# Sparse MoE path: expert activations laid out in 32-partition bands and transposed on VectorE into a double-buffered actT, replacing the TensorE transpose

A Trainium2 kernel in raw Bass, reviewed for correctness before it was run.

## The reference

~~~python
import math
import jax, jax.numpy as jnp
from jax import lax
import numpy as np
D_MODEL = 1024
BATCH = 1
SEQ = 256
DEPTH = 1
DEC_BATCH = 8
DEC_SEQ = 8
PAST_LEN = 2048
PAGE_SIZE = 128
SSD_INNER = 2 * D_MODEL
SSD_HEAD_DIM = 64
SSD_HEADS = SSD_INNER // SSD_HEAD_DIM
SSD_STATE = 128
SSD_GROUPS = 4
SSD_HPG = SSD_HEADS // SSD_GROUPS
CONV_K = 4
CONV_DIM = SSD_INNER + 2 * SSD_GROUPS * SSD_STATE
SSD_CHUNK = 128
GLA_HEADS = 4
GLA_KEY_DIM = D_MODEL // 2
GLA_VAL_DIM = D_MODEL
GLA_DK = GLA_KEY_DIM // GLA_HEADS
GLA_DV = GLA_VAL_DIM // GLA_HEADS
GLA_GATE_RANK = 16
GLA_TAU = 16.0
GLA_CHUNK = 64
N_EXPERTS = 16
N_EXPERT_GROUPS = 4
EXPERTS_PER_GROUP = N_EXPERTS // N_EXPERT_GROUPS
TOP_K = 2
EXPERT_FF = D_MODEL // 2
EPS = 1e-6
IN_SIZES = (SSD_INNER, CONV_DIM, SSD_HEADS, GLA_KEY_DIM, GLA_KEY_DIM, GLA_VAL_DIM, GLA_VAL_DIM,
            GLA_GATE_RANK, D_MODEL, D_MODEL)
IN_DIM = sum(IN_SIZES)
IN_OFFSETS = tuple(int(o) for o in np.cumsum(IN_SIZES)[:-1])
kernel_name = "hybrid_ssd_gla_moe_adaln_step"
def rms_norm(x, w):
    xf = x.astype(jnp.float32)
    y = xf * lax.rsqrt(jnp.mean(xf * xf, axis=-1, keepdims=True) + EPS)
    return (y * w.astype(jnp.float32)).astype(x.dtype)
def chunk_major(a, chunk):
    bt, s = a.shape[:2]
    nc = -(-s // chunk)
    pad = nc * chunk - s
    a = jnp.pad(a, [(0, 0), (0, pad)] + [(0, 0)] * (a.ndim - 2))
    return a.reshape((bt, nc, chunk) + a.shape[2:]).swapaxes(0, 1)
def unchunk(a, s):
    nc, bt, chunk = a.shape[:3]
    return a.swapaxes(0, 1).reshape((bt, nc * chunk) + a.shape[3:])[:, :s]
def causal_conv(u, buf, w, b):
    s = u.shape[1]
    full = jnp.concatenate([buf.astype(u.dtype), u], axis=1)
    out = b + full[:, 0:s] * w[0]
    for i in range(1, CONV_K):
        out = out + full[:, i:i + s] * w[i]
    return out, full[:, -(CONV_K - 1):]
def ssd_chunked(x, dt, a, bm, cm, state0):
    s = x.shape[1]
    chunk = min(SSD_CHUNK, s)
    f32 = jnp.float32
    mask = jnp.tril(jnp.ones((chunk, chunk), dtype=bool))
    xs = (chunk_major(x.astype(f32), chunk), chunk_major(dt.astype(f32), chunk),
          chunk_major(bm.astype(f32), chunk), chunk_major(cm.astype(f32), chunk))
    def body(state, inp):
        xc, dtc, bc, cc = inp
        cs = jnp.cumsum(dtc * a, axis=1)
        seg = cs[:, :, None, :] - cs[:, None, :, :]
        decay = jnp.exp(jnp.where(mask[None, :, :, None], seg, -jnp.inf))
        cb = jnp.repeat(jnp.einsum('bign,bjgn->bijg', cc, bc), SSD_HPG, axis=-1)
        xdt = xc * dtc[..., None]
        y = jnp.einsum('bijh,bjhp->bihp', cb * decay, xdt)
        ch = jnp.repeat(cc, SSD_HPG, axis=2)
        y = y + jnp.einsum('bihn,bhpn->bihp', ch, state) * jnp.exp(cs)[..., None]
        bh = jnp.repeat(bc, SSD_HPG, axis=2) * jnp.exp(cs[:, -1:, :] - cs)[..., None]
        state = state * jnp.exp(cs[:, -1, :])[:, :, None, None] + jnp.einsum('bjhn,bjhp->bhpn', bh, xdt)
        return state, y
    state, ys = lax.scan(body, state0.astype(f32), xs)
    return unchunk(ys, s), state
def gla_chunked(q, k, v, lg, state0):
    s = q.shape[1]
    chunk = min(GLA_CHUNK, s)
    f32 = jnp.float32
    mask = jnp.tril(jnp.ones((chunk, chunk), dtype=bool))
    xs = (chunk_major(q.astype(f32), chunk), chunk_major(k.astype(f32), chunk),
          chunk_major(v.astype(f32), chunk), chunk_major(lg.astype(f32), chunk))
    def body(state, inp):
        qc, kc, vc, gc = inp
        g = jnp.cumsum(gc, axis=1)
        seg = g[:, :, None] - g[:, None, :]
        decay = jnp.exp(jnp.where(mask[None, :, :, None, None], seg, -jnp.inf))
        att = jnp.einsum('bihk,bjhk,bijhk->bijh', qc, kc, decay)
        o = jnp.einsum('bijh,bjhv->bihv', att, vc)
        o = o + jnp.einsum('bihk,bhkv->bihv', qc * jnp.exp(g), state)
        kd = kc * jnp.exp(g[:, -1:] - g)
        state = state * jnp.exp(g[:, -1])[..., None] + jnp.einsum('bjhk,bjhv->bhkv', kd, vc)
        return state, o
    state, os_ = lax.scan(body, state0.astype(f32), xs)
    return unchunk(os_, s), state
def route(h, w_router, router_bias):
    t = h.shape[0]
    scores = jax.nn.sigmoid(h.astype(jnp.float32) @ w_router.astype(jnp.float32))
    biased = scores + router_bias.astype(jnp.float32)
    grp = biased.reshape(t, N_EXPERT_GROUPS, EXPERTS_PER_GROUP)
    grp_score = lax.top_k(grp, TOP_K)[0].sum(-1)
    best = jnp.argmax(grp_score, axis=-1)
    gmask = jnp.repeat(jnp.arange(N_EXPERT_GROUPS)[None, :] == best[:, None], EXPERTS_PER_GROUP, axis=-1)
    _, idx = lax.top_k(jnp.where(gmask, biased, -jnp.inf), TOP_K)
    w = jnp.take_along_axis(scores, idx, axis=-1)
    w = w / jnp.sum(w, axis=-1, keepdims=True)
    return jnp.sum(jax.nn.one_hot(idx, N_EXPERTS, dtype=jnp.float32) * w[..., None], axis=1)
def moe_ffn(h, comb, wg, wu, wd):
    out = jnp.zeros_like(h)
    for e in range(N_EXPERTS):
        ye = (jax.nn.silu(h @ wg[e]) * (h @ wu[e])) @ wd[e]
        out = out + comb[:, e:e + 1].astype(h.dtype) * ye
    return out
def layer_fwd(x, c, conv_buf, ssm_state, gla_state, p, w_router, router_bias):
    bt, s, _ = x.shape
    f32 = jnp.float32
    mod = (jax.nn.silu(c) @ p['w_ada'] + p['b_ada'])[:, None, :]
    sh1, sc1, g1, sh2, sc2, g2 = jnp.split(mod, 6, axis=-1)
    h = rms_norm(x, p['norm1_w']) * (1 + sc1) + sh1
    z, xbc, dt, q, k, v, r, glr, ga, gb = jnp.split(h @ p['w_in'], IN_OFFSETS, axis=-1)
    xbc, conv_new = causal_conv(xbc, conv_buf, p['conv_w'], p['conv_b'])
    xbc = jax.nn.silu(xbc)
    xs, bm, cm = jnp.split(xbc, [SSD_INNER, SSD_INNER + SSD_GROUPS * SSD_STATE], axis=-1)
    xs = xs.reshape(bt, s, SSD_HEADS, SSD_HEAD_DIM)
    bm = bm.reshape(bt, s, SSD_GROUPS, SSD_STATE)
    cm = cm.reshape(bt, s, SSD_GROUPS, SSD_STATE)
    dtp = jax.nn.softplus(dt.astype(f32) + p['dt_bias'].astype(f32))
    a = -jnp.exp(p['a_log'].astype(f32))
    y_ssd, ssm_new = ssd_chunked(xs, dtp, a, bm, cm, ssm_state)
    y_ssd = y_ssd + p['d_skip'].astype(f32)[:, None] * xs.astype(f32)
    y_ssd = y_ssd.reshape(bt, s, SSD_INNER).astype(x.dtype) * jax.nn.silu(z)
    y_ssd = rms_norm(y_ssd.reshape(bt, s, SSD_GROUPS, SSD_INNER // SSD_GROUPS),
                     p['ssd_norm_w'].reshape(SSD_GROUPS, SSD_INNER // SSD_GROUPS))
    branch_a = y_ssd.reshape(bt, s, SSD_INNER) @ p['w_ssd_br']
    q = q.reshape(bt, s, GLA_HEADS, GLA_DK) * (GLA_DK ** -0.5)
    k = k.reshape(bt, s, GLA_HEADS, GLA_DK)
    v = v.reshape(bt, s, GLA_HEADS, GLA_DV)
    lg = jax.nn.log_sigmoid((glr @ p['gla_gate_up'] + p['gla_gate_b']).astype(f32)) / GLA_TAU
    lg = lg.reshape(bt, s, GLA_HEADS, GLA_DK)
    o, gla_new = gla_chunked(q, k, v, lg, gla_state)
    o = rms_norm(o.astype(x.dtype), p['gla_norm_w'])
    o = o.reshape(bt, s, GLA_VAL_DIM) * jax.nn.silu(r)
    branch_b = o @ p['w_gla_br']
    gate_a = jax.nn.sigmoid(ga + p['merge_b'][:D_MODEL])
    gate_b = jax.nn.sigmoid(gb + p['merge_b'][D_MODEL:])
    mixed = (gate_a * branch_a + gate_b * branch_b) @ p['w_out']
    x = x + g1 * mixed
    h2 = (rms_norm(x, p['norm2_w']) * (1 + sc2) + sh2).reshape(bt * s, D_MODEL)
    comb = route(h2, w_router, router_bias)
    y_moe = moe_ffn(h2, comb, p['w_exp_gate'], p['w_exp_up'], p['w_exp_down']).reshape(bt, s, D_MODEL)
    x = x + g2 * y_moe
    return x, conv_new, ssm_new.astype(x.dtype), gla_new.astype(x.dtype)
def setup_inputs(seed: int = 0) -> dict:
    key = jax.random.key(seed)
    ks = iter(jax.random.split(key, 40))
    nrm = lambda shape, scale: jax.random.normal(next(ks), shape, jnp.float32) * scale
    dt0 = jnp.exp(jax.random.uniform(next(ks), (DEPTH, SSD_HEADS), jnp.float32)
                  * (math.log(0.1) - math.log(0.001)) + math.log(0.001))
    return {
        "x_prompt": nrm((BATCH, SEQ, D_MODEL), 1.0),
        "x_sample": nrm((DEC_BATCH, DEC_SEQ, D_MODEL), 1.0),
        "c_prompt": nrm((BATCH, D_MODEL), 1.0),
        "c_sample": nrm((DEC_BATCH, D_MODEL), 1.0),
        "state_conv": nrm((DEPTH, DEC_BATCH, CONV_K - 1, CONV_DIM), 1.0),
        "state_ssm": nrm((DEPTH, DEC_BATCH, SSD_HEADS, SSD_HEAD_DIM, SSD_STATE), 0.1),
        "state_gla": nrm((DEPTH, DEC_BATCH, GLA_HEADS, GLA_DK, GLA_DV), 0.1),
        "w_ada": nrm((DEPTH, D_MODEL, 6 * D_MODEL), 0.3 * D_MODEL ** -0.5),
        "b_ada": nrm((DEPTH, 6 * D_MODEL), 0.02),
        "norm1_w": 1.0 + nrm((DEPTH, D_MODEL), 0.02),
        "w_in": nrm((DEPTH, D_MODEL, IN_DIM), D_MODEL ** -0.5),
        "conv_w": nrm((DEPTH, CONV_K, CONV_DIM), 0.5),
        "conv_b": nrm((DEPTH, CONV_DIM), 0.02),
        "dt_bias": dt0 + jnp.log(-jnp.expm1(-dt0)),
        "a_log": jnp.log(jax.random.uniform(next(ks), (DEPTH, SSD_HEADS), jnp.float32, 1.0, 16.0)),
        "d_skip": 1.0 + nrm((DEPTH, SSD_HEADS), 0.1),
        "ssd_norm_w": 1.0 + nrm((DEPTH, SSD_INNER), 0.02),
        "w_ssd_br": nrm((DEPTH, SSD_INNER, D_MODEL), SSD_INNER ** -0.5),
        "gla_gate_up": nrm((DEPTH, GLA_GATE_RANK, GLA_KEY_DIM), GLA_GATE_RANK ** -0.5),
        "gla_gate_b": nrm((DEPTH, GLA_KEY_DIM), 0.1),
        "gla_norm_w": 1.0 + nrm((DEPTH, GLA_DV), 0.02),
        "w_gla_br": nrm((DEPTH, GLA_VAL_DIM, D_MODEL), GLA_VAL_DIM ** -0.5),
        "merge_b": nrm((DEPTH, 2 * D_MODEL), 0.02),
        "w_out": nrm((DEPTH, D_MODEL, D_MODEL), D_MODEL ** -0.5),
        "norm2_w": 1.0 + nrm((DEPTH, D_MODEL), 0.02),
        "w_router": nrm((D_MODEL, N_EXPERTS), D_MODEL ** -0.5),
        "router_bias": nrm((N_EXPERTS,), 0.01),
        "w_exp_gate": nrm((DEPTH, N_EXPERTS, D_MODEL, EXPERT_FF), D_MODEL ** -0.5),
        "w_exp_up": nrm((DEPTH, N_EXPERTS, D_MODEL, EXPERT_FF), D_MODEL ** -0.5),
        "w_exp_down": nrm((DEPTH, N_EXPERTS, EXPERT_FF, D_MODEL), EXPERT_FF ** -0.5),
        "final_norm_w": 1.0 + nrm((D_MODEL,), 0.02),
    }
def reference(x_prompt, x_sample, c_prompt, c_sample, state_conv, state_ssm, state_gla,
              w_ada, b_ada, norm1_w, w_in, conv_w, conv_b, dt_bias, a_log, d_skip, ssd_norm_w,
              w_ssd_br, gla_gate_up, gla_gate_b, gla_norm_w, w_gla_br, merge_b, w_out, norm2_w,
              w_router, router_bias, w_exp_gate, w_exp_up, w_exp_down, final_norm_w):
    bp = x_prompt.shape[0]
    dt_ = x_prompt.dtype
    xp, xs = x_prompt, x_sample
    conv_p, ssm_p, gla_p, conv_s, ssm_s, gla_s = [], [], [], [], [], []
    for l in range(DEPTH):
        p = dict(w_ada=w_ada[l], b_ada=b_ada[l], norm1_w=norm1_w[l], w_in=w_in[l], conv_w=conv_w[l],
                 conv_b=conv_b[l], dt_bias=dt_bias[l], a_log=a_log[l], d_skip=d_skip[l],
                 ssd_norm_w=ssd_norm_w[l], w_ssd_br=w_ssd_br[l], gla_gate_up=gla_gate_up[l],
                 gla_gate_b=gla_gate_b[l], gla_norm_w=gla_norm_w[l], w_gla_br=w_gla_br[l],
                 merge_b=merge_b[l], w_out=w_out[l], norm2_w=norm2_w[l], w_exp_gate=w_exp_gate[l],
                 w_exp_up=w_exp_up[l], w_exp_down=w_exp_down[l])
        zc = jnp.zeros((bp, CONV_K - 1, CONV_DIM), dt_)
        zs = jnp.zeros((bp, SSD_HEADS, SSD_HEAD_DIM, SSD_STATE), dt_)
        zg = jnp.zeros((bp, GLA_HEADS, GLA_DK, GLA_DV), dt_)
        xp, cp, sp, gp = layer_fwd(xp, c_prompt, zc, zs, zg, p, w_router, router_bias)
        xs, cs_, ss, gs = layer_fwd(xs, c_sample, state_conv[l], state_ssm[l], state_gla[l], p, w_router, router_bias)
        conv_p.append(cp); ssm_p.append(sp); gla_p.append(gp)
        conv_s.append(cs_); ssm_s.append(ss); gla_s.append(gs)
    y_prompt = rms_norm(xp, final_norm_w)
    y_sample = rms_norm(xs, final_norm_w)
    return (y_prompt, y_sample, jnp.stack(conv_p), jnp.stack(ssm_p), jnp.stack(gla_p),
            jnp.stack(conv_s), jnp.stack(ssm_s), jnp.stack(gla_s))
_drawn_inputs = setup_inputs
def setup_inputs(seed=0):
    import zlib
    import numpy as np
    out = dict(_drawn_inputs(seed))
    spreads = {}
    factors = {'d_skip': 8.0,
     'ssd_norm_w': 8.0,
     'gla_norm_w': 8.0,
     'merge_b': 8.0,
     'norm2_w': 4.352,
     'router_bias': 3.61,
     'final_norm_w': 2.762}
    for name, (base, spread) in spreads.items():
        noise = np.random.default_rng([zlib.crc32(name.encode()), seed]).standard_normal(out[name].shape)
        drawn = base * np.exp(spread * noise) if base else spread * noise
        out[name] = __import__('jax').numpy.asarray(drawn.astype(out[name].dtype))
    for name, factor in factors.items():
        out[name] = (out[name] * factor).astype(out[name].dtype)
    return out
~~~

## The kernel before

This version passed the check below.

Parts that the change does not touch are left out, as marked.

~~~python
from contextlib import ExitStack
import numpy as np
import concourse.bass as bass
from concourse import mybir
ALU = mybir.AluOpType
ACT = mybir.ActivationFunctionType
AX = mybir.AxisListType
F32 = mybir.dt.float32
U8 = mybir.dt.uint8
P = 128
D = 1024
KT = D // P
NP_, NS, ST = 256, 8, 8
NSAMP = NS * ST
T = NP_ + NSAMP
NSEQ = 1 + NS
QUAD = 32
HEADS, HD, NSTATE, GROUPS = 32, 64, 128, 4
PAIRS = HEADS // 2
PPG = PAIRS // GROUPS
GH, GDK, GDV = 4, 128, 256
RANK = 16
CONVK = 4
NX, NBC = 16, 8
NCONV = NX + NBC
E, EG, EPG = 16, 4, 4
EPS = 1e-6
TOP = 2
CAP = 96
ROUNDS = 2
STEP_PAIRS = [0, 2, 1, 3]
XROWS = TOP * T
TAU = 16.0
R = 6
CH = 2048
NEG = -3.0e38
LEVELS = [1, 256, 128, 64, 32, 16, 8, 4, 2]
NL = len(LEVELS)
MASKED = LEVELS[2:]
EXTW = CONVK - 1 + NP_ + NS * (CONVK - 1 + ST)
S0 = CONVK - 1 + NP_
SW = CONVK - 1 + ST
V_ADA, V_N1, V_N2, V_FIN, V_CB, V_SSDN, V_MRG = 0, 48, 56, 64, 72, 96, 112
V_CW, V_GB, V_GN, V_DS = 128, 224, 228, 230
NV = V_DS + PAIRS
C_ONE = 0
C_EPS = C_ONE + P
C_QS = C_EPS + 1
C_ID = C_QS + NSEQ
C_U = C_ID + P
C_R = C_U + P
C_RS = C_R + P
C_US = C_RS + T
C_USD = C_US + P
C_RSS = C_USD + NSAMP
C_SEL = C_RSS + P
C_SEQ = C_SEL + 2 * NSAMP
C_SEQS = C_SEQ + ROUNDS * 2
C_M2 = C_SEQS + NS
C_PR = C_M2 + 2
C_YR = C_PR + 16 + 4
C_QE = C_YR + E
NC = C_QE + E
W_Z, W_X, W_B, W_C, W_DT, W_Q, W_K, W_V, W_R, W_GLR, W_GA, W_GB = (
    0, 2048, 4096, 4608, 5120, 5152, 5664, 6176, 7200, 8224, 8240, 9264)
def weight_order():
# ... lines 67 to 77 left out
    for e in range(E):
        out += [("gate", e, 0), ("gate", e, 1), ("up", e, 0), ("up", e, 1)]
        if e:
            out += [("down", e - 1, 0), ("down", e - 1, 1)]
    return out + [("down", E - 1, 0), ("down", E - 1, 1)]
ORDER = weight_order()
C_P1 = 8
KEPT = 2
KEPT_SLOTS = [(C_P1 + i) % 6 for i in range(KEPT)]
C_P2 = C_P1 + 8
C_P3 = C_P2 + 32
C_GB = C_P3 + 12
C_GLA = C_GB + 4
C_SSD = C_GLA + 4
C_OUT = C_SSD + 8
C_MOE = C_OUT + 4
N_CHUNK = len(ORDER)
F_SLOT = [5, 9, 14, 18]
N2 = 32
ROUTER_OS = 26
ROUTER_LOGITS = 2
DISPATCH_IDX = 7
DISPATCH_META = 11
DISPATCH_STEPS = 16
SHIFT_QUAD = [0, 1, 2, 3, 1, 2]
TURNS = [(0, 0), (1, 0), (2, 0), (0, 1), (1, 1), (2, 1)]
# ... lines 104 to 106 left out
AHEAD = 3
BLOCKS = CAP // QUAD
WIDE = BLOCKS * P
LEAD = R - 2
def build(nc, d):
    ctx = ExitStack()
    with ctx:
        def sb(name, shape, dt=F32):
            return ctx.enter_context(nc.sbuf_tensor(name, shape, dt))
        def sem(name):
            return ctx.enter_context(nc.semaphore(name))
# ... lines 118 to 150 left out
        G_SIZE = 9900
        G = sb("G", [P, G_SIZE])
        adaS = sb("adaS", [P, 2, 256])
        ada0 = G[:, 0:1024].rearrange("p (b c) -> p b c", b=4)
        class Carve:
            def __init__(self, region, width):
                self.region, self.width, self.at = region, width, 0
            def take(self, *dims, part=P):
                n = int(np.prod(dims))
                a = self.region[0:part, self.at:self.at + n]
                self.at += n
                assert self.at <= self.width, (self.at, self.width)
# ... lines 163 to 193 left out
        L = ssd.take(4, T).rearrange("p (b a) t -> p b a t", b=2)
# ... lines 195 to 206 left out
        EB = prc.take(NS, HEADS)
# ... lines 208 to 233 left out
        gsc = moe.take(3, EG)
        geq = moe.take(3, EG)
        gone = moe.take(3, EG)
        mx = moe.take(3, 1)
        mx2 = moe.take(3, 1)
        mb = moe.take(3, E)
        eq = moe.take(3, E)
        o12 = moe.take(6, E)
        o1, o2 = o12[:, 0:3], o12[:, 3:6]
        os_ = moe.take(4, E)
        pos = moe.take(3, 3 * E)
        comb = pos[:, 2]
        picks = moe.take(3, 3 * E)
        sel = moe.take(TOP, 9)
        cnt = moe.take(E)
        cin = moe.take(E)
        mf = moe.take(E + 1)
        meta = sb("meta", [P, E + 1], mybir.dt.int32)
        idx = sb("idx", [P, TOP, 6], mybir.dt.uint32)
        wr = sb("wr", [P, KT, QUAD])
        rb = sb("rb", [P, E])
        combB = xsF
        hT = regA[:, 2560:5632].rearrange("p (a c) -> p a c", a=3)
        xsf = xsF[:, :, :].rearrange("p k t -> p (k t)")
        y2 = xsf[:, 0:3072].rearrange("p (a c) -> p a c", a=3)
        oF_ = oF[:, :, :].rearrange("p k t -> p (k t)")
        heS = xsf.rearrange("p (k r) -> p k r", k=KT)
        heF = oF_[:, 0:2 * KT * CAP].rearrange("p (b k c) -> p b k c", b=2, k=KT)
        hF_ = hF[:, :, :].rearrange("p k t -> p (k t)")
        yE = hF_[:, 0:2 * 2 * WIDE].rearrange("p (v c) -> p v c", v=2)
        actT = hF_[:, 4 * WIDE:5 * WIDE].rearrange("p (k c) -> p k c", k=BLOCKS)
        xs01 = hF_[:, 0:2 * D].rearrange("p (a c) -> p a c", a=2)
        bcf = bcF[:, :, :].rearrange("p k t -> p (k t)")
        sgt = regA[:, 2560:2560 + 4 * T].rearrange("p (k t) -> p k t", t=T)
        actF = oF_[:, 0:8 * T].rearrange("p (b k t) -> p b k t", b=2, t=T)
        sgE = oF_[:, 16 * CAP:16 * CAP + WIDE]
        actE = oF_[:, 16 * CAP + WIDE:16 * CAP + 2 * WIDE]
        kept = [rF[:, :, :].rearrange("p k t -> p (k t)")[:, 0:CH], bcf[:, 0:CH]]
        extra = [bcf[:, 0:CH], bp[:, 0:CH], rF[:, :, :].rearrange("p k t -> p (k t)")[:, 0:CH]]
        def rows_at(at):
            return xsFw[:, bass.ds(at, NX * T)].rearrange("p (k r) -> p k r", k=KT)[:, :, 0:CAP]
        yacc = zF[:, 0:KT, :]
        x2 = zF[:, 0:KT, :]
        osq = regA[:, 0:KT * T].rearrange("p (k t) -> p k t", t=T)
        rsg = gF
        def ps(name):
            return ctx.enter_context(nc.psum_tensor(name, [P, 512], F32))
        pj = [ps("pjA"), ps("pjB")]
        states = ctx.enter_context(nc.psum_tensor("states", [P, 4, 512], F32))
        b = [ps("bank0"), states[:, 0, :], states[:, 1, :], states[:, 2, :], ps("bank4"), states[:, 3, :]]
        upd = [b[1], b[2], b[3], b[5]]
        ident = cst[:, C_ID:C_ID + P]
        upper = cst[:, C_U:C_U + P]
        after = cst[:, C_R:C_R + P]
        ones = cst[:, C_ONE:C_ONE + P]
        reset = cst[:, C_RS:C_RS + T]
        upper_s = cst[:, C_US:C_US + P]
        upper_d = cst[:, C_USD:C_USD + NSAMP]
        after_s = cst[:, C_RSS:C_RSS + P]
        pick = cst[:, C_SEL:C_SEL + 2 * NSAMP].rearrange("p (a t) -> p a t", a=2)
        seq4 = cst[0:NSAMP, C_SEQ:C_SEQ + ROUNDS * 2]
# ... lines 295 to 302 left out
        TT = [(0, P, P), (P, 2 * P, P), (NP_, T, NSAMP)]
# ... lines 304 to 367 left out
        s_cbc = sem("s_cbc")
        s_rd = sem("s_rd")
        s_ys = sem("s_ys")
        s_xt = sem("s_xt")
# ... lines 372 to 427 left out
        s_hea = sem("s_hea")
        s_hev = sem("s_hev")
        s_esg = sem("s_esg")
        s_eac = sem("s_eac")
        s_eya = sem("s_eya")
        s_eyv = sem("s_eyv")
# ... lines 434 to 449 left out
        def few(eng):
            eng.wait_ge(s_dsp, DISPATCH_META)
            return eng.value_load(meta[0:1, E:E + 1], min_val=0, max_val=T) <= CAP
        def moe_chunk(eng, e, j, back=0):
            if isinstance(e, int):
# ... lines 455 to 464 left out
        def moe_index(e, j):
            if j < 4:
                return 6 * e - 2 + j if e else j
            return 6 * e + (4 if e < E - 1 else 0) + j
        def moe_used(eng, e, j, back=0):
            if isinstance(e, int):
                eng.wait_ge(s_used, C_MOE + moe_index(e - back, j) + 1)
# ... lines 472 to 507 left out
        def _(sp):
# ... lines 509 to 524 left out
            def ssd_in(q):
                if q >= 2:
                    sp.wait_ge(s_rd, GH + q - 1)
                    sp.wait_ge(s_sm, q - 1)
                else:
# ... lines 530 to 643 left out
            with sp.If(few(sp)):
# ... lines 645 to 648 left out
                def y_out(e, back, v):
# ... lines 650 to 656 left out
                    sp.wait_ge(s_eyv, n + 1)
                    sp.dma_start(rows[:, 0:2 * WIDE], yE[0:CAP, v]).then_inc(s_yd[v], 16)
                    sp.dma_start(rows[:, 2 * WIDE:D].rearrange("(b i) c -> i b c", b=BLOCKS),
                                 yE[CAP:P, v].rearrange("p (b c) -> p b c", b=BLOCKS)).then_inc(s_yd[v], 16)
                def one(e, v):
                    refills(e)
# ... lines 663 to 684 left out
        def _(pe):
# ... lines 686 to 731 left out
            opened = [pj[0], pj[1], b[0], b[1]]
            def part(i, tiles):
                pe.wait_ge(s_h, i + 1)
                pe.wait_ge(s_mp, i + 1)
# ... lines 736 to 787 left out
            def level(j):
# ... lines 789 to 799 left out
                if size == 256:
                    pe.matmul(bank[:, 0:P], left[:, 0:P], right[:, P:2 * P], start=True, stop=True).then_inc(s_gp, 1)
                    return
                for c0, c1, rows in TT[:3 if size <= ST else 2]:
# ... lines 804 to 814 left out
            def gla_read(hd):
# ... lines 816 to 818 left out
                for c in range(4):
                    mm = pe.matmul(b[4][QUAD * c:QUAD * c + QUAD, :], qg[:, 2 * ST * c:2 * ST * c + QUAD],
                                   sgi[:, 2 * c:2 * c + 2, :].rearrange("p a c -> p (a c)"), start=True, stop=True,
                                   tile_position=(0, QUAD * c))
                mm.then_inc(s_rd, 1)
            def gla_o(hd):
                a = att[:, hd % 2, :]
# ... lines 826 to 976 left out
            def state_read(q):
# ... lines 978 to 986 left out
                for c, (c0, win) in enumerate(windows(bcFw, 4 + g)):
                    mm = pe.matmul(b[1][c0:c0 + QUAD, 0:2 * P], win,
                                   sn[:, q % 2, 2 * c:2 * c + 2, :].rearrange("p a c -> p (a c)"),
                                   start=True, stop=True, tile_position=(0, c0))
                mm.then_inc(s_rd, 1)
            x_turn(0)
            for q in range(PAIRS):
# ... lines 994 to 1001 left out
                pe.wait_ge(s_xdd, 3 * q + 2)
                pe.matmul(b[0][:, 3 * P:4 * P], bT[:, 0, g * P:g * P + P], xd[:, 2, :], start=True, stop=False)
                pe.matmul(b[0][:, 3 * P:4 * P], bT[:, 1, g * P:g * P + P], xd[:, 1, :],
                          start=False, stop=True).then_inc(s_pf, 1)
                if q:
                    pe.wait_ge(s_yv, 3 * q - 1)
# ... lines 1008 to 1015 left out
                for j in range(2):
                    pe.matmul(b[4][:, NP_:T], yS[:, q % 2, j, :], pick[:, j, :], start=False, stop=True,
                              skip_group_check=True)
                pe.matmul(b[4][:, T:T + P], xd[:, 0, :], cbm[:, g % 2, T:T + P], start=True, stop=True).then_inc(s_y, 1)
                pe.wait_ge(s_xdd, 3 * q + 3)
# ... lines 1021 to 1025 left out
                for c in range(4):
                    rows = slice(QUAD * c, QUAD * c + QUAD)
                    mm = pe.matmul(upd[c][:, 0:2 * P], bT[rows, 2, g * P:g * P + P],
                                   xd[rows, 3:5, :].rearrange("p a c -> p (a c)"), start=True, stop=True,
                                   tile_position=(QUAD * c, 0))
                mm.then_inc(s_sn, 1)
                if q + 1 < PAIRS:
# ... lines 1033 to 1037 left out
            def y_sums():
                pe.wait_ge(s_sa, PAIRS)
                pe.wait_ge(s_pfc, PAIRS)
                for g in range(GROUPS):
                    pe.wait_ge(s_ysm, 2 * GROUPS + g + 1)
                    pe.matmul(b[g][:, 0:T], ones, zF[:, 4 * g, :], start=True, stop=True).then_inc(s_yss, 1)
            def tile(w, half, src, k0, first, last):
                for k in range(KT):
                    mm = pe.matmul(pj[half][:, 0:T], w[:, k, half * P:half * P + P], src[:, k0 + k, :],
                                   start=(first and k == 0), stop=(last and k == KT - 1), skip_group_check=True)
                mm.then_inc(s_used if half else s_first, 1)
            pe.wait_ge(s_ev, 80)
# ... lines 1050 to 1060 left out
            for k in range(KT):
                q = k % 4 * QUAD
                mm = pe.matmul(b[0][q:q + QUAD, 0:NSEQ], wr[:, k, :], mod[:, 24 + k, :], start=(k < 4), stop=(k >= 4),
                               tile_position=(0, q), skip_group_check=True)
            mm.then_inc(s_rtq, 1)
            pe.wait_ge(s_ynv, 6 + KT)
# ... lines 1067 to 1075 left out
            def square_sum(t):
                pe.wait_ge(s_sq, t + 1)
                mm = pe.matmul(b[0][:, 0:T], ones, rs4[:, 2 + t % 2, :], start=(t == 0), stop=(t == KT - 1),
                               skip_group_check=True)
                mm.then_inc(s_nss, 1)
            def router(ks):
                for k in ks:
                    pe.wait_ge(s_hk, 2 * k + 2)
                    q = k % 4 * QUAD
                    mm = pe.matmul(b[1][q:q + QUAD, 0:T], wr[:, k, :], hF[:, k, :], start=(k < 4), stop=(k >= 4),
                                   tile_position=(0, q), skip_group_check=True)
                return mm
            turn_bank = [b[3], pj[0], pj[1], b[4], b[5], b[0]]
            def turn_u(n):
                t, half = TURNS[n]
                c0, c1, rows = TT[t]
                for k in range(4):
                    pe.matmul(turn_bank[n][0:rows, k * P:k * P + P], hF[:, 4 * half + k, c0:c1], ident,
                              start=(k == 0), stop=False, skip_group_check=True)
            def shift_rows():
                flat_mod = mod[:, :, :].rearrange("p a q -> p (a q)")
                for k in range(KT):
                    at = (24 + k) * NSEQ
                    for q in range(4):
                        mm = pe.matmul(b[4 + k // 4][QUAD * q:QUAD * q + QUAD, k % 4 * P:k % 4 * P + P],
                                       flat_mod[:, at:at + QUAD], ident, start=True, stop=True, tile_position=(0, QUAD * q))
                mm.then_inc(s_ht, 1)
            def turn_shift(n):
# ... lines 1104 to 1107 left out
                pe.matmul(turn_bank[n][0:rows, :], left, shR[q:q + left.shape[0], 512 * half:512 * half + 512],
                          start=False, stop=True, tile_position=(q, 0), skip_group_check=True).then_inc(s_ht, 1)
            pe.wait_ge(s_mxv, 24)
            for c in range(4):
# ... lines 1112 to 1130 left out
            for t, (c0, c1, rows) in enumerate(TT):
                mm = pe.matmul(b[0][0:rows, t:t + 1], rst[:, c0:c1], ident[:, 0:1], start=True, stop=True)
            mm.then_inc(s_rtp, 1)
            pe.wait_ge(s_rqc, 1)
# ... lines 1135 to 1155 left out
            for t in range(1, 4):
                mm = pe.matmul(ranks[:, t * E:], ones, flat_os[:, 0:(4 - t) * E], start=False, stop=True,
                               skip_group_check=True)
            mm.then_inc(s_rank, 1)
            pe.wait_ge(s_htc, 6)
            pe.wait_ge(s_gsx, 1)
            for n in range(12):
                if n >= 4:
                    pe.wait_ge(s_tmc, n - 3)
                bank = (b[4], b[5], pj[0], pj[1])[n % 4]
                for k in range(4):
                    f = 4 * (n % 2) + k
                    if n < 6:
                        c0, c1, rows = TT[n // 2]
                        mm = pe.transpose(bank[0:rows, k * P:k * P + P], x2[:, f, c0:c1], ident)
                    elif n < 10:
                        col = vec[:, V_FIN + f:V_FIN + f + 1] if n < 8 else mod[:, 40 + f, 0:1]
                        mm = pe.matmul(bank[:, k * P:k * P + P], col.to_broadcast([P, P]), ident, start=True, stop=True)
                    else:
                        mm = pe.transpose(bank[0:NSAMP, k * P:k * P + P], gsx[:, f, :], ident)
                mm.then_inc(s_tm, 1)
            def turn_tokens(t):
                pe.wait_ge(s_xe[0] if t == 0 else s_xe[1], 32 if t == 0 else 48)
                if t:
                    pe.wait_ge(s_htc, 6 + t)
                    pe.wait_ge(s_hev, t)
                src = xs01[:, t, :] if t < 2 else hT[:, t - 2, :]
                for k in range(KT):
                    mm = pe.transpose(b[k // 4][:, (k % 4) * P:(k % 4 + 1) * P], src[:, k * P:(k + 1) * P], ident)
                mm.then_inc(s_xt2, 1)
            def tiled(bank, rows, w, first, last):
                for c in range(BLOCKS):
                    pe.matmul(bank[CAP:P, c * P:(c + 1) * P], rows(c, True), w[:, WIDE:512],
                              start=first and c == 0, stop=last, tile_position=(0, CAP), skip_group_check=True)
                for c in range(BLOCKS):
                    mm = pe.matmul(bank[QUAD * c:QUAD * c + QUAD, 0:WIDE], rows(c, False), w[:, 0:WIDE],
                                   start=first, stop=last, tile_position=(0, QUAD * c), skip_group_check=True)
                return mm
            def gate_up(e, v):
                he = heS[:, :, 0:CAP] if isinstance(e, int) and e == 0 else heF[:, v]
                for part, used in ((0, s_esg), (1, s_eac)):
                    if not (isinstance(e, int) and e == 0):
                        pe.wait_ge(used, e)
                    for half in range(2):
                        w = moe_chunk(pe, e, 2 * part + half)
                        for k in range(4):
                            mm = tiled(b[2 + part], lambda c, tail: he[:, 4 * half + k, QUAD * c:QUAD * c + QUAD],
                                       w[:, k, :], half + k == 0, half == 1 and k == 3)
                        mm.then_inc(s_used, 1)
            def down(e, back):
                pe.wait_ge(s_hev, XROWS // P + e - back + 1)
                for h in range(2):
                    w = moe_chunk(pe, e, 4 + h, back)
                    if not (isinstance(e, int) and e == back):
                        pe.wait_ge(s_eyv if h else s_eya, e - back)
                    for k in range(4):
                        mm = tiled(pj[h], lambda c, tail: actT[:, k, QUAD * c:QUAD * c + QUAD] if k < BLOCKS
                                   else actT[:, c, CAP:P], w[:, k, :], k == 0, k == 3)
                    mm.then_inc(s_used, 1)
            def turn_act(e):
                pe.wait_ge(s_eac, e + 1)
                for k in range(BLOCKS):
                    mm = pe.transpose(b[4][:, k * P:(k + 1) * P], actE[:, k * P:(k + 1) * P], ident)
                mm.then_inc(s_rd, 1)
            with pe.If(few(pe)):
                pe.wait_ge(s_tmc, 12)
                turn_tokens(0)
                pe.wait_ge(s_htc, 7)
                pe.wait_ge(s_hev, 1)
                def one(e, v):
                    if not (isinstance(e, int) and e == 0):
                        pe.wait_ge(s_hea, e)
                    gate_up(e, v)
                    if isinstance(e, int) and e == 0:
                        for t in range(1, XROWS // P):
                            turn_tokens(t)
                    else:
                        down(e, 1)
                    turn_act(e)
                experts(pe, one)
                down(E - 1, 0)
            with pe.Else():
                pe.wait_ge(s_hk, 2 * KT + KT + 2)
                pe.wait_ge(s_tmc, 12)
                for t, (c0, c1, rows) in enumerate(TT):
                    mm = pe.transpose(b[2][0:E, c0:c1], comb[0:rows, t * E:(t + 1) * E], ident[0:rows, 0:rows])
                mm.then_inc(s_ctr, 1)
                pe.wait_ge(s_ctc, 1)
                for e in range(E):
                    if e >= 2:
                        pe.wait_ge(s_cbx, e - 1)
                    pe.matmul(b[4 + e % 2][:, 0:T], ident[0:E, e:e + 1].to_broadcast([E, P]), combF[0:E, 0:T],
                              start=True, stop=True).then_inc(s_cbb, 1)
                def up(e):
                    for part, used in ((0, s_sg), (1, s_au)):
                        w = [moe_chunk(pe, e, 2 * part + half) for half in range(2)]
                        for f in range(4):
                            if not (isinstance(e, int) and e == 0 and f < 2):
                                pe.wait_ge(used, 4 * e + f - 1)
                            for k in range(KT):
                                mm = pe.matmul(b[2 * part + f % 2][:, 0:T], w[k // 4][:, k % 4, f * P:f * P + P],
                                               hF[:, k, :], start=(k == 0), stop=(k == KT - 1))
                                if f == 3 and k == 3:
                                    mm.then_inc(s_used, 1)
                            mm.then_inc(s_used if f == 3 else s_first, 1)
                def down_(e, v, back):
                    for c in range(2):
                        w = moe_chunk(pe, e, 4 + c, back)
                        for t in range(4):
                            if not (isinstance(e, int) and e == back and c == 0 and t < 2):
                                pe.wait_ge(s_ya, 8 * e + (4 * c + t - 1 - 8 * back))
                            for k in range(4):
                                if c == 0 and t == 0:
                                    pe.wait_ge(s_ac, 4 * e + (k + 1 - 4 * back))
                                mm = pe.matmul(pj[t % 2][:, 0:T], w[:, k, t * P:t * P + P], actF[:, v, k, :],
                                               start=(k == 0), stop=(k == 3))
                            mm.then_inc(s_dn, 1) if t < 3 else mm.then_inc(s_used, 1)
                def one(e, v):
                    up(e)
                    if not (isinstance(e, int) and e == 0):
                        down_(e, 1 - v, 1)
                experts(pe, one)
                down_(E - 1, (E - 1) % 2, 0)
                pe.wait_ge(s_ya, 8 * E)
                for t, (c0, c1, rows) in enumerate(TT):
                    for half in range(2):
# ... lines 1282 to 1284 left out
                        for k in range(4):
                            mm = pe.transpose(b[n % 2][0:rows, k * P:k * P + P], yacc[:, 4 * half + k, c0:c1], ident)
                        mm.then_inc(s_yt, 1)
        def down_done(eng, e, c, t, back):
            if t < 3:
                eng.wait_ge(s_dn, 6 * e + (3 * c + t + 1 - 6 * back))
            else:
                moe_used(eng, e, 4 + c, back)
        def part_done(eng, e, part, f):
            if f == 3:
                moe_used(eng, e, 2 * part + 1)
            else:
                eng.wait_ge(s_first, 6 * e + (C_MOE + 3 * part + f + 1))
        def halves(a, n, size):
            v = a[:, 0:n].rearrange("p (b s) -> p b s", s=size)
# ... lines 1300 to 1307 left out
        def _(act):
# ... lines 1309 to 1315 left out
            act.activation(hF[:, 4:8, :], oF[:, 4:8, :], ACT.Square).then_inc(s_silc, 1)
            def root(n, bank):
                act.wait_ge(s_nss, n)
                act.activation(rst[:, :], bank[:, 0:T], ACT.Sqrt, bias=eps, scale=1.0 / D).then_inc(s_nsd, 1)
            def ada_copy(c, src):
                act.wait_ge(s_used, C_P2 + 2 * (c - 8) + 2)
# ... lines 1322 to 1336 left out
            def evac(g):
                tile_done(act, g)
                src = (b[g - 2] if g in (2, 3) else pj[g % 2])[:, 0:T]
                if g < 4:
                    act.activation(qF[:, g, :], src, ACT.Copy, scale=float(GDK) ** -0.5).then_inc(s_ev, 1)
# ... lines 1342 to 1388 left out
            for s in range(N2):
# ... lines 1390 to 1404 left out
                if s - 1 in F_SLOT:
                    hd = F_SLOT.index(s - 1)
                    act.wait_ge(s_rd, hd + 1)
                    if hd:
                        act.wait_ge(s_o, hd)
# ... lines 1410 to 1470 left out
            for q in range(PAIRS):
# ... lines 1472 to 1474 left out
                for t in before:
                    evac(48 + t)
                act.wait_ge(s_rd, GH + q + 1)
                if q >= 2:
                    act.wait_ge(s_y, q - 1)
# ... lines 1480 to 1537 left out
            with act.If(few(act)):
# ... lines 1539 to 1549 left out
                def one(e, v):
                    if isinstance(e, int) and e == 0:
                        moe_used(act, 0, 1)
                        act.activation(sgE, b[2][:, 0:WIDE], ACT.Silu).then_inc(s_esg, 1)
                        copy_tokens(1)
                        act.wait_ge(s_htc, 8)
                        act.wait_ge(s_hev, 2)
                        rows_of(0, 1, 0)
                        for t in range(2, XROWS // P):
                            copy_tokens(t)
                        act.wait_ge(s_htc, 6 + XROWS // P)
                        act.wait_ge(s_hev, XROWS // P)
                        return
                    if not (isinstance(e, int) and e == E - 1):
                        rows_of(e, 1 - v, 1)
                    moe_used(act, e, 1)
                    act.wait_ge(s_eac, e)
                    act.activation(sgE, b[2][:, 0:WIDE], ACT.Silu).then_inc(s_esg, 1)
                    y_half(e, 1 - v, 1)
                def y_half(e, v, back):
# ... lines 1570 to 1572 left out
                    act.activation(yE[:, v].rearrange("p (b c) -> p b c", b=BLOCKS)[:, :, 0:P],
                                   pj[0][:, 0:WIDE].rearrange("p (b c) -> p b c", b=BLOCKS), ACT.Copy).then_inc(s_eya, 1)
                experts(act, one)
                y_half(E - 1, (E - 1) % 2, 0)
# ... lines 1577 to 1726 left out
        def _(dve):
# ... lines 1728 to 1809 left out
            def merge(j):
# ... lines 1811 to 1824 left out
                if size == 256:
                    dve.tensor_copy(a[:, T:T + P], bank[:, 0:P]).then_inc(s_gcp, 1)
                    return
                m = lvm[:, MASKED.index(size), :]
# ... lines 1829 to 2018 left out
            for t in range(8):
                dve.wait_ge(s_used if t % 2 else s_first, C_GLA + t // 2 + 1)
                mv(dve.tensor_tensor(gbF[:, t, :], gbF[:, t, :], pj[t % 2][:, 0:T], ALU.mult))
                if t == 2:
                    for g in range(GROUPS):
# ... lines 2024 to 2036 left out
            for t in range(8):
                dve.wait_ge(s_used if t % 2 else s_first, C_SSD + 2 * (t // 2) + 2)
                dve.wait_ge(s_sil, 6 + t)
                mv(dve.tensor_tensor(rF[:, t, :], rF[:, t, :], pj[t % 2][:, 0:T], ALU.mult))
                mv.wait()
                mv(dve.tensor_tensor(gbF[:, t, :], gbF[:, t, :], rF[:, t, :], ALU.add))
# ... lines 2043 to 2047 left out
            dve.memset(os_, 0.0)
            dve.memset(xsFw[:, NX * T:NX * T + CAP], 0.0)
            dve.memset(r3, 1.0)
            dve.memset(combF[:, T:], 0.0)
# ... lines 2052 to 2064 left out
            for t in range(8):
                dve.wait_ge(s_used if t % 2 else s_first, C_OUT + t // 2 + 1)
                residual(pj[t % 2], 16, t, mv, rs4[:, t % 2, :])
                dve.tensor_scalar(hF[:, t, 0:NP_], x2[:, t, 0:NP_], modA[:, t, 0:1], None, ALU.mult).then_inc(s_hk, 1)
                mv.wait()
# ... lines 2070 to 2142 left out
                                    yrow.unsqueeze(1).to_broadcast([P, 3, E]), ALU.add))
            dstep(dve.tensor_scalar(mf[:, 0:E], mf[:, 0:E], 1.0, None, ALU.add))
            dstep(dve.tensor_reduce(mf[:, E:E + 1], cnt, AX.X, ALU.max))
            dstep(dve.tensor_copy(meta[:, :], mf))
            assert ds_.n == DISPATCH_META, ds_.n
            for j, o_ in enumerate((o1, o2)):
                dstep(dve.tensor_tensor(picks[:, 1:3], pos[:, 1:3], flat(o_).unsqueeze(1).to_broadcast([P, 2, 3 * E]), ALU.mult))
                dstep(dve.tensor_reduce(sel[:, j, 3:9].unsqueeze(2),
                                        picks[:, 1:3].rearrange("p a (b c) -> p (a b) c", b=3), AX.X, ALU.add))
            dstep(dve.tensor_copy(idx[:, :, 3:6], sel[:, :, 3:6]))
            assert ds_.n == DISPATCH_STEPS, ds_.n
            cm = Chain(dve, s_cmb)
            def gated(t, rows):
                if cm.n:
                    cm.wait()
                y_ = hT[0:rows, t, :]
                dve.tensor_tensor(y_, y_, gT[0:rows, t // 2, :], ALU.mult).then_inc(s_gm, 1)
            with dve.If(few(dve)):
                def copy_tokens(t):
                    dve.wait_ge(s_xt2, t + 1)
                    dve.tensor_copy(heS[:, 4:8, t * P:(t + 1) * P], b[1][:, :].rearrange("p (k c) -> p k c", k=4)
                                    ).then_inc(s_hev, 1)
                copy_tokens(0)
                def y_half(e, v, back):
                    moe_used(dve, e, 5, back)
                    if not (isinstance(e, int) and e - back < 2):
                        dve.wait_ge(s_yd[v], 16 * e - (16 * back + 16 * v))
                    dve.tensor_copy(yE[:, v].rearrange("p (b c) -> p b c", b=BLOCKS)[:, :, P:2 * P],
                                    pj[1][:, 0:WIDE].rearrange("p (b c) -> p b c", b=BLOCKS)).then_inc(s_eyv, 1)
                def one(e, v):
                    if not (isinstance(e, int) and e == 0):
                        turned(e, 1)
                    moe_used(dve, e, 3)
                    dve.wait_ge(s_esg, e + 1)
                    if not (isinstance(e, int) and e == 0):
                        dve.wait_ge(s_rd, GH + PAIRS + e)
                    dve.tensor_tensor(actE, sgE, b[3][:, 0:WIDE], ALU.mult).then_inc(s_eac, 1)
                    if isinstance(e, int) and e == 0:
                        for t in range(1, XROWS // P):
                            copy_tokens(t)
                    else:
                        y_half(e, 1 - v, 1)
                def turned(e, back):
                    dve.wait_ge(s_rd, GH + PAIRS + 1 - back + e)
                    if not (isinstance(e, int) and e == back):
                        moe_used(dve, e, 5, back + 1)
                    dve.tensor_copy(actT, b[4][:, 0:WIDE].rearrange("p (k c) -> p k c", k=BLOCKS)).then_inc(s_hev, 1)
                experts(dve, one)
                turned(E - 1, 0)
                y_half(E - 1, (E - 1) % 2, 0)
                for t, (c0, c1, rows) in enumerate(TT):
                    dve.wait_ge(s_w1, t + 1)
                    cm(dve.scalar_tensor_tensor(hT[0:rows, t, :], y2[0:rows, t, :], sel[0:rows, 1, 6 + t:7 + t],
                                                hT[0:rows, t, :], ALU.mult, ALU.add))
                    gated(t, rows)
            with dve.Else():
                dve.wait_ge(s_ht, 7)
                dve.reciprocal(rst[:, :], rst[:, :]).then_inc(s_rst, 1)
                dve.wait_ge(s_rst, 6)
                hm = Chain(dve, s_hk, 2 * KT)
                hm(dve.tensor_tensor(hF[:, :, :], hF[:, :, :], rst[:, :].unsqueeze(1).to_broadcast([P, KT, T]), ALU.mult))
                hm.wait()
                for k in range(KT):
                    hm(dve.tensor_scalar(hF[:, k, 0:NP_], hF[:, k, 0:NP_], mod[:, 24 + k, 0:1], None, ALU.add))
                h_ = hF[:, :, NP_:T].rearrange("p k (s t) -> p k s t", t=ST)
                hm(dve.tensor_tensor(h_, h_, mod[:, 24:32, 1:].unsqueeze(3).to_broadcast([P, KT, NS, ST]), ALU.add))
                dve.wait_ge(s_tm, 12)
                def one(e, v):
                    for f in range(4):
                        if not (isinstance(e, int) and e < 2):
                            moe_used(dve, e, 5, 2)
                        dve.wait_ge(s_sg, 4 * e + (f + 1))
                        part_done(dve, e, 1, f)
                        dve.tensor_tensor(actF[:, v, f, :], sgt[:, f, :], b[2 + f % 2][:, 0:T],
                                          ALU.mult).then_inc(s_au, 1)
                    if not (isinstance(e, int) and e == 0):
                        add_down(e, 1)
                def add_down(e, back):
                    for c in range(2):
                        for t in range(4):
                            down_done(dve, e, c, t, back)
                            row = yacc[:, 2 * t + c, :]
                            if isinstance(e, int) and e == back:
                                dve.tensor_copy(row, pj[t % 2][:, 0:T]).then_inc(s_ya, 1)
                            else:
                                if c == 0 and t == 0:
                                    dve.wait_ge(s_ya, 8 * e - 8 * back)
                                dve.tensor_tensor(row, row, pj[t % 2][:, 0:T], ALU.add).then_inc(s_ya, 1)
                experts(dve, one)
                add_down(E - 1, 0)
# ... lines 2233 to 2242 left out
def constants():
# ... lines 2244 to 2269 left out
    c[:, C_PR + 16:C_PR + 20] = 4 - np.arange(4)
    c[:, C_YR:C_YR + E] = CAP * np.arange(E) - 1
    c[:, C_EPS] = EPS
    c[:, C_QE:C_QE + E] = i[:, None] % QUAD == np.arange(E)
# ... lines 2274 to 2281 left out
def kernel(**inputs):
# ... lines 2283 to 2321 left out
    arrays = {
# ... lines 2323 to 2326 left out
        "gup": np.tile(np.pad(a["gla_gate_up"][0], ((0, QUAD - RANK), (0, 0))), (4, 1)),
# ... lines 2328 to 2335 left out
    }
    nc = _bacc.Bacc("TRN2", target_bir_lowering=False, num_devices=1)
    arrays = {f"in_{k}": np.ascontiguousarray(v) for k, v in arrays.items()}
    d = {k[3:]: nc.dram_tensor(k, v.shape, mybir.dt.from_np(v.dtype), kind="ExternalInput").ap() for k, v in arrays.items()}
    for k, shape in outs.items():
        d[k] = nc.dram_tensor(f"out_{k}", shape, F32, kind="ExternalOutput").ap()
    d["xd"] = nc.dram_tensor("xd", (XROWS + CAP, D), F32, kind="Internal").ap()
    d["yd"] = nc.dram_tensor("yd", (E, CAP, D), F32, kind="Internal").ap()
    d["csd"] = nc.dram_tensor("csd", (HEADS, T), F32, kind="Internal").ap()
# ... lines 2345 to 2355 left out
~~~

## The change

The change takes the per-expert activation transpose off TensorE and drops its PSUM round trip through `b[4]`. Gate and up products are written so that quadrant q holds hidden columns k·128+32q+f. A VectorE transpose of independent 32×32 blocks then yields the stationary operand that the down projection needs. `actT` gets two buffers, so expert e's transpose can run while expert e−1's down projection still reads the other half.

~~~diff
--- before.py
+++ after.py
@@ -260,9 +260,9 @@
         heS = xsf.rearrange("p (k r) -> p k r", k=KT)
         heF = oF_[:, 0:2 * KT * CAP].rearrange("p (b k c) -> p b k c", b=2, k=KT)
         hF_ = hF[:, :, :].rearrange("p k t -> p (k t)")
         yE = hF_[:, 0:2 * 2 * WIDE].rearrange("p (v c) -> p v c", v=2)
-        actT = hF_[:, 4 * WIDE:5 * WIDE].rearrange("p (k c) -> p k c", k=BLOCKS)
+        actT = hF_[:, 4 * WIDE:6 * WIDE].rearrange("p (v c) -> p v c", v=2)
         xs01 = hF_[:, 0:2 * D].rearrange("p (a c) -> p a c", a=2)
         bcf = bcF[:, :, :].rearrange("p k t -> p (k t)")
         sgt = regA[:, 2560:2560 + 4 * T].rearrange("p (k t) -> p k t", t=T)
         actF = oF_[:, 0:8 * T].rearrange("p (b k t) -> p b k t", b=2, t=T)
@@ -1184,13 +1184,20 @@
                     mm = pe.transpose(b[k // 4][:, (k % 4) * P:(k % 4 + 1) * P], src[:, k * P:(k + 1) * P], ident)
                 mm.then_inc(s_xt2, 1)
             def tiled(bank, rows, w, first, last):
                 for c in range(BLOCKS):
-                    pe.matmul(bank[CAP:P, c * P:(c + 1) * P], rows(c, True), w[:, WIDE:512],
+                    pe.matmul(bank[CAP:P, c * P:(c + 1) * P], rows(c), w[:, WIDE:512],
                               start=first and c == 0, stop=last, tile_position=(0, CAP), skip_group_check=True)
                 for c in range(BLOCKS):
-                    mm = pe.matmul(bank[QUAD * c:QUAD * c + QUAD, 0:WIDE], rows(c, False), w[:, 0:WIDE],
+                    mm = pe.matmul(bank[QUAD * c:QUAD * c + QUAD, 0:WIDE], rows(c), w[:, 0:WIDE],
                                    start=first, stop=last, tile_position=(0, QUAD * c), skip_group_check=True)
+                return mm
+            def banded(bank, rows, w, first, last):
+                w_ = w.rearrange("p (k q f) -> p q k f", q=4, f=QUAD)
+                for c in range(BLOCKS):
+                    for q in range(4):
+                        mm = pe.matmul(bank[QUAD * q:QUAD * q + QUAD, c * P:(c + 1) * P], rows(c), w_[:, q],
+                                       start=first and c == 0, stop=last, tile_position=(0, QUAD * q), skip_group_check=True)
                 return mm
             def gate_up(e, v):
                 he = heS[:, :, 0:CAP] if isinstance(e, int) and e == 0 else heF[:, v]
                 for part, used in ((0, s_esg), (1, s_eac)):
@@ -1198,26 +1205,21 @@
                         pe.wait_ge(used, e)
                     for half in range(2):
                         w = moe_chunk(pe, e, 2 * part + half)
                         for k in range(4):
-                            mm = tiled(b[2 + part], lambda c, tail: he[:, 4 * half + k, QUAD * c:QUAD * c + QUAD],
+                            mm = banded(b[2 + part], lambda c: he[:, 4 * half + k, QUAD * c:QUAD * c + QUAD],
                                        w[:, k, :], half + k == 0, half == 1 and k == 3)
                         mm.then_inc(s_used, 1)
-            def down(e, back):
+            def down(e, back, v):
                 pe.wait_ge(s_hev, XROWS // P + e - back + 1)
+                act_ = actT[:, v]
                 for h in range(2):
                     w = moe_chunk(pe, e, 4 + h, back)
                     if not (isinstance(e, int) and e == back):
                         pe.wait_ge(s_eyv if h else s_eya, e - back)
                     for k in range(4):
-                        mm = tiled(pj[h], lambda c, tail: actT[:, k, QUAD * c:QUAD * c + QUAD] if k < BLOCKS
-                                   else actT[:, c, CAP:P], w[:, k, :], k == 0, k == 3)
+                        mm = tiled(pj[h], lambda c: act_[:, c * P + k * QUAD:c * P + k * QUAD + QUAD], w[:, k, :], k == 0, k == 3)
                     mm.then_inc(s_used, 1)
-            def turn_act(e):
-                pe.wait_ge(s_eac, e + 1)
-                for k in range(BLOCKS):
-                    mm = pe.transpose(b[4][:, k * P:(k + 1) * P], actE[:, k * P:(k + 1) * P], ident)
-                mm.then_inc(s_rd, 1)
             with pe.If(few(pe)):
                 pe.wait_ge(s_tmc, 12)
                 turn_tokens(0)
                 pe.wait_ge(s_htc, 7)
@@ -1229,12 +1231,11 @@
                     if isinstance(e, int) and e == 0:
                         for t in range(1, XROWS // P):
                             turn_tokens(t)
                     else:
-                        down(e, 1)
-                    turn_act(e)
+                        down(e, 1, 1 - v)
                 experts(pe, one)
-                down(E - 1, 0)
+                down(E - 1, 0, (E - 1) % 2)
             with pe.Else():
                 pe.wait_ge(s_hk, 2 * KT + KT + 2)
                 pe.wait_ge(s_tmc, 12)
                 for t, (c0, c1, rows) in enumerate(TT):
@@ -2169,27 +2170,21 @@
                         dve.wait_ge(s_yd[v], 16 * e - (16 * back + 16 * v))
                     dve.tensor_copy(yE[:, v].rearrange("p (b c) -> p b c", b=BLOCKS)[:, :, P:2 * P],
                                     pj[1][:, 0:WIDE].rearrange("p (b c) -> p b c", b=BLOCKS)).then_inc(s_eyv, 1)
                 def one(e, v):
-                    if not (isinstance(e, int) and e == 0):
-                        turned(e, 1)
                     moe_used(dve, e, 3)
                     dve.wait_ge(s_esg, e + 1)
-                    if not (isinstance(e, int) and e == 0):
-                        dve.wait_ge(s_rd, GH + PAIRS + e)
                     dve.tensor_tensor(actE, sgE, b[3][:, 0:WIDE], ALU.mult).then_inc(s_eac, 1)
+                    if not (isinstance(e, int) and e < 2):
+                        moe_used(dve, e, 5, 2)
+                    dve.wait_ge(s_eac, e + 1)
+                    dve.transpose(actT[:, v], actE).then_inc(s_hev, 1)
                     if isinstance(e, int) and e == 0:
                         for t in range(1, XROWS // P):
                             copy_tokens(t)
                     else:
                         y_half(e, 1 - v, 1)
-                def turned(e, back):
-                    dve.wait_ge(s_rd, GH + PAIRS + 1 - back + e)
-                    if not (isinstance(e, int) and e == back):
-                        moe_used(dve, e, 5, back + 1)
-                    dve.tensor_copy(actT, b[4][:, 0:WIDE].rearrange("p (k c) -> p k c", k=BLOCKS)).then_inc(s_hev, 1)
                 experts(dve, one)
-                turned(E - 1, 0)
                 y_half(E - 1, (E - 1) % 2, 0)
                 for t, (c0, c1, rows) in enumerate(TT):
                     dve.wait_ge(s_w1, t + 1)
                     cm(dve.scalar_tensor_tensor(hT[0:rows, t, :], y2[0:rows, t, :], sel[0:rows, 1, 6 + t:7 + t],
~~~

## The check

The check is the build for the chip, then a run in the instruction-level simulator with its race detector on. The run must end, and the outputs must be finite and agree with the reference within bounds. The ways it can end:

A. it passes
B. a data race: two accesses to the same memory (SBUF, PSUM or DRAM) that nothing orders, a PSUM bank conflict among them
C. a semaphore race: a wait that different increments can meet, or an increment or clear that is not ordered with a wait and can change what the wait sees
D. deadlock or hang: instructions wait on each other for ever, whether the build finds the cycle, the simulator stops, or the run times out
E. NaN or inf turns up in an output or on the way
F. wrong values: finite, but they differ from the reference by more than the check allows
G. a read of memory that was never written or still holds another tile's data, or an access out of bounds
H. the build refuses the kernel: no space, an operand or instruction that the hardware rules do not allow, or a check of the builder such as low-precision accumulation
I. the chip stops the program with an error

## The review, before the run

**Layout (safe).** `banded` writes `bank[32q+i, 128c+32k+f]` = token 32c+i, hidden k·128+32q+f. The Trainium skill's VectorE page says the engine's transpose turns each 32×32 block independently. That gives `actT[32q+f, 128c+32k+i]`. `act_[:, c*P + k*QUAD : ...]` is therefore hidden chunk k by the tokens of block c, which matches `w[:, k, :]` in `down`.

**PSUM flags (safe).** `start=first and c == 0` fires once per quadrant. The skill's PSUM page gives a clear over bank × written quadrants. Columns for c=1 and c=2 then find clear bits and overwrite, and later k accumulate. Reuse of `b[2]` and `b[3]` is still held by `s_esg` and `s_eac`.

**Build.** `w_[:, q]` is a [128, 4, 32] moving operand against a 2-D [32, 128] output. The sizes agree at 128. A strict shape check is a small risk.

**Bounds.** `actT` now ends at 6·384 = 2304, inside hF's 8·320 = 2560.

**Overlap of actT with xs01 (not safe).** `xs01 = hF_[:, 0:2 * D]`, so `xs01[:, 1]` is columns 1024–2047. `actT[:, 0]` is columns 1536–1919.
- Previously `actT` was first written in `turned(1, 1)`. That waited on the `s_rd` increment of `turn_act(0)`, which PE issued after all of its `turn_tokens`.
- Now the write is `dve.transpose(actT[:, v], actE)` inside `one(0)`. Its waits are gate/up chunk use, `s_esg` and `s_eac`. All of these can be met as soon as `gate_up(0)` has finished.
- PE executes `turn_tokens(1)` after `gate_up(0)`. Its k = 4, 5, 6 transposes read `xs01[:, 1]` columns 512–895, exactly hF columns 1536–1919.
- Nothing orders that read before the VectorE write. The DMA that fills `xs01[:, 1]` is also unordered with it, because only PE waits for it, through `s_xe[1]` after `gate_up(0)`.

**Counts on s_hev (not safe).** XROWS // P = 5. Before the change the increments were copy_tokens(0..4) = 1..5, then the turned activations from 6. The transpose for expert 0 now increments before `for t in range(1, XROWS // P): copy_tokens(t)`. The sequence becomes copy(0)=1, transpose(0)=2, copy(1)=3, copy(2)=4, copy(3)=5, copy(4)=6. The waits were not moved:
- `turn_tokens(2)` waits `pe.wait_ge(s_hev, 2)` before overwriting `b[1]`. Value 2 no longer means that VectorE has copied block 1 out of `b[1]`. `s_htc` covers only ScalarE's copy. PE can write `b[1]` while copy_tokens(1) reads it, which is also a bank conflict. Trips 3 and 4 are off by one in the same way.
- ScalarE's `act.wait_ge(s_hev, 2)` before `rows_of(0, 1, 0)` no longer covers VectorE's write of `heS[:, 4:8, 128:256]`. Expert 1's 96-row window can reach into those columns.
- `act.wait_ge(s_hev, XROWS // P)` is met after copy_tokens(3), so block 4 may still be missing for later experts.

All `s_hev` increments come from one in-order engine, so which increment meets each wait is determined. This is a data race, not an ambiguous semaphore.

**Other counts.** `down(e, back)` waits 6 + e − back. For e=1, back=1 that is 6 = five copies plus transpose(0). The last `down` needs 21 = 5 + 16. No deadlock was found.

**Reuse of actT from e=2 on.** `moe_used(dve, e, 5, 2)` waits for `down(e-2)`, which is correct. The `actE` read-after-write is held by `dve.wait_ge(s_eac, e + 1)`.

**Removed s_rd.** The visible waits at GH+PAIRS+… were removed together with their increments.

**Path taken.** 640 picks over 16 experts average 40, so the `few` branch at 96 is likely the one that runs.

**Least trusted place:** the VectorE `one(e, v)` at e = 0, where the transpose precedes the remaining copy_tokens. Both its destination and its `s_hev` increment come too early. Even if the timing kept the values right, the race detector should report it.

A 0.01, B 0.88, C 0.02, D 0.01, E 0.01, F 0.03, G 0.01, H 0.03, I 0.00

Forecast: B

## The result

The version failed with a data race.

~~~text
RaceCondition: Single-core race (core 0)
WRITE(hF) without proper synchronization with prior op READ(hF) which is PE instruction #2231, but this WRITE is only synchronized with PE instructions through #2226.
Prior Instruction I-3754 :  PE Matmult out=[dt.float32@states_set:[[2048, 128], [1, 128]]] in=[dt.float32@cst_set+138:[[1356, 128], [1, 128]], dt.float32@hF_set+1536:[[2576, 128], [1, 128]]] start_tensor_calc=True stop_tensor_calc=True is_transpose=True tile_size=(128, 128) tile_position=(0, 0) 
Current Instruction I-9344 : DVE StreamTranspose wait:S[s_eac]>=1 out=[dt.float32@hF_set+1536:[[2576, 128], [1, 384]]] in=[dt.float32@oF_set+1920:[[2560, 128], [1, 384]]]  update:S[s_hev]++1
~~~

## The repair

A later version passed the same check. Against the failing version:

~~~diff
--- before.py
+++ after.py
@@ -2167,28 +2167,33 @@
                 def y_half(e, v, back):
                     moe_used(dve, e, 5, back)
                     if not (isinstance(e, int) and e - back < 2):
                         dve.wait_ge(s_yd[v], 16 * e - (16 * back + 16 * v))
                     dve.tensor_copy(yE[:, v].rearrange("p (b c) -> p b c", b=BLOCKS)[:, :, P:2 * P],
                                     pj[1][:, 0:WIDE].rearrange("p (b c) -> p b c", b=BLOCKS)).then_inc(s_eyv, 1)
                 def one(e, v):
                     moe_used(dve, e, 3)
                     dve.wait_ge(s_esg, e + 1)
+                    if not (isinstance(e, int) and e == 0):
+                        dve.wait_ge(s_hev, XROWS // P + e)
                     dve.tensor_tensor(actE, sgE, b[3][:, 0:WIDE], ALU.mult).then_inc(s_eac, 1)
-                    if not (isinstance(e, int) and e < 2):
-                        moe_used(dve, e, 5, 2)
-                    dve.wait_ge(s_eac, e + 1)
-                    dve.transpose(actT[:, v], actE).then_inc(s_hev, 1)
                     if isinstance(e, int) and e == 0:
                         for t in range(1, XROWS // P):
                             copy_tokens(t)
+                        turned(e, v)
                     else:
+                        turned(e, v)
                         y_half(e, 1 - v, 1)
+                def turned(e, v):
+                    dve.wait_ge(s_eac, e + 1)
+                    if not (isinstance(e, int) and e < 2):
+                        moe_used(dve, e, 5, 2)
+                    dve.transpose(actT[:, v], actE).then_inc(s_hev, 1)
                 experts(dve, one)
                 y_half(E - 1, (E - 1) % 2, 0)
                 for t, (c0, c1, rows) in enumerate(TT):
                     dve.wait_ge(s_w1, t + 1)
                     cm(dve.scalar_tensor_tensor(hT[0:rows, t, :], y2[0:rows, t, :], sel[0:rows, 1, 6 + t:7 + t],
                                                 hT[0:rows, t, :], ALU.mult, ALU.add))
                     gated(t, rows)
             with dve.Else():
                 dve.wait_ge(s_ht, 7)
~~~

## Which parts matter

Each of these was run through the same check:

- only the part of the repair at lines 2176 to 2180 (from `dve.tensor_tensor(actE, sgE, b[3][:, 0:WIDE], ALU.mult).then_inc(s_eac`) of the failing version: deadlocked ("DeadlockException: Deadlock detected! / simulate(): machine quiescent with 8 timeline(s) still parked — deadlock: /   core 0 I-3991: parked on SemWait { wait: SyncWait { sync_type: semaphore, id: 234, ant_name: Some("s_hev"), wait_mode: sem_ge_imm, wait_value: Some(6), wait_reg: None }, receive_overhead_ns: 12 }")
- only the part of the repair at lines 2184 to 2186 (from `else:`) of the failing version: failed with a data race, as before

## Why

**The fault.** In the VectorE `one(e, v)`, the new `dve.transpose(actT[:, v], actE).then_inc(s_hev, 1)` also runs at e = 0. There it stands ahead of `for t in range(1, XROWS // P): copy_tokens(t)`. Its destination is memory that PE has yet to read.

**The addresses.** WIDE is 3·128 = 384, so `actT[:, 0]` is hF columns 4·384 = 1536 to 1919. `xs01 = hF_[:, 0:2 * D]` puts `xs01[:, 1]` at columns 1024 to 2047. `turn_tokens(1)` transposes that row block. Its k = 4 step reads columns 1024 + 512 = 1536 to 1663 and writes `b[1][:, 0:128]`, which is `states[:, 0, :]`. That is the tool's prior instruction: `hF_set+1536`, `is_transpose=True`, output in `states_set`. The current instruction waits `S[s_eac]>=1` and writes `hF_set+1536` over 384 columns, so it is the e = 0 transpose with v = 0.

**The order.** At e = 0 VectorE waits for `moe_used(dve, 0, 3)`, `s_esg` ≥ 1 and `s_eac` ≥ 1. On the PE side these reach only to the end of `gate_up(0)`. PE issues `turn_tokens(1)` after that. The message fits: synchronised through #2226, with the offending read at #2231. That is the fifth instruction later, and k = 4 is the fifth transpose of `turn_tokens(1)`. In the version before, the first write of `actT` waited for `turn_act(0)`, which PE issued after all the `turn_tokens`.

**A second fault from the same placement.** Transpose(0) takes the count 2 on `s_hev`, and copy_tokens(1) to (4) become 3 to 6. The wait `pe.wait_ge(s_hev, t)` in `turn_tokens(2)` then no longer proves that VectorE has emptied `b[1]`. ScalarE's waits for 2 and for `XROWS // P` slip by one in the same way. The code's arithmetic shows this. No tool message reports it, since the run stopped at the first race.

**The repair.** For e = 0 it moves the transpose to `turned(e, v)` after the copies. copy_tokens(1) waits `s_xt2` ≥ 2, and that increment sits on the last transpose of `turn_tokens(1)`. VectorE is in order, so the write now follows the read and, through PE's `s_xe` wait, the DMA that filled `xs01[:, 1]`. The counts return to copies 1 to 5 and transpose(0) = 6. This cures both faults and does not merely silence the check.

**What the parts show.**
- The part at 2176 to 2180 removes the early transpose and adds `dve.wait_ge(s_hev, XROWS // P + e)`. It puts no transpose back, so `s_hev` stops at 5 and a wait for 6 parks for ever. Two of the printed waits have that value: PE's in `down(1, 1, …)`, after `gate_up(1)`, and VectorE's new one in `one(1)`. The tool does not name the engine. I-3991 lies near PE's I-3754 rather than VectorE's I-9344, which suggests PE. Neither holds up the other: the increment is simply missing.
- The part at 2184 to 2186 adds the later `turned` calls but leaves the early transpose in place, and the race remains.

So removal and re-issue are both needed.

**Not settled.** The added `s_hev` wait for e ≥ 1 holds `tensor_tensor` of trip e until transpose(e−1) has read `actE`. It does nothing for the reported e = 0 write. The repair without it was not run, so whether the check demands it is unknown. The `turned` helper and its call in the `else` branch leave the order for e ≥ 1 as it was.

## On a chip

It can do harm. The Trainium skill's architecture page says engines run independently and that unsynchronised access to the same memory is a real hazard: if the transpose lands before PE's read, `turn_tokens(1)` turns activations instead of token rows, and if the token DMA lands after it, `actT[:, 0]` is spoiled for the down projection. In the simulated run the read came first, and how often a chip would do otherwise was not run.

## The review in hindsight

The review was right, in letter and in place. The deciding step was to compute both column ranges in hF, find that `actT[:, 0]` lies inside `xs01[:, 1]`, and then ask which PE instructions the e = 0 waits cover. "PE executes `turn_tokens(1)` after `gate_up(0)`. Its k = 4, 5, 6 transposes read `xs01[:, 1]` columns 512–895" names the very instruction the tool reported, k = 4. The recount of `s_hev` also matches what the repair restores, though the tool never reached it.

One real gap: "The visible waits at GH+PAIRS+… were removed together with their increments" checks only that no wait is left without its increments. It does not ask what the removed `dve.wait_ge(s_rd, GH + PAIRS + e)` protected, which was the rewrite of `actE` in `tensor_tensor` while the previous trip's reader may still be in flight. The review looked at `actE` for read-after-write only. The repair adds an `s_hev` wait at that spot, though no run shows the check needs it.

The review's bound of 2560 columns follows from the indexing of hF as 8·320, while the tool prints a row step of 2576 for `hF_set`. The allocation is in lines left out, and 2304 is inside both.

## What to carry to other kernels

When a producer moves to another engine or earlier in a trip, list every view that shares its destination memory and find the wait that orders the write after each one's last reader. The old, longer path may have supplied that order by accident. When an increment joins a shared counter ahead of others, write out the new sequence and test each existing wait against it, since a threshold can be met by a different event. When a wait is deleted together with its increment, name the buffer it protected and what protects it now.
